# A change to a kernel

A Trainium2 kernel in Tile for eight cores. Each change is traced through the code before it is run; then its result is given, and at the end why.

## The inputs

From the reference program:

~~~python
D_MODEL = 1024
BATCH = 1
SEQ = 256
DEPTH = 2
ROPE_THETA = 10000.0
LN_EPS = 1e-5
ATT_GROUPS = ((128, 1), (512, 4), (2048, 16))
ATT_HEADS_PER_GROUP = 4
ATT_HEADS = ATT_HEADS_PER_GROUP * len(ATT_GROUPS)
ATT_HEAD_DIM = 128
ATT_BLOCK = 128
ATT_OUT = ATT_HEADS_PER_GROUP * ATT_HEAD_DIM
LRU_WIDTH = D_MODEL
LRU_BLOCKS = 16
LRU_BLOCK_DIM = LRU_WIDTH // LRU_BLOCKS
CONV_WIDTH = 4
LRU_C = 8.0
RET_HEADS = 4
RET_DK = 256
RET_DV = 256
RET_CHUNK = 128
PEER_HEADS = 8
PEER_NKEYS = 128
PEER_EXPERTS = PEER_NKEYS * PEER_NKEYS
PEER_QDIM = 256
PEER_TOPK = 16
PEER_BLOCK = 128
DEEPNORM_ALPHA = (2 * DEPTH) ** 0.25
DEEPNORM_BETA = (8 * DEPTH) ** -0.25
IN_SPLITS = (ATT_HEADS * ATT_HEAD_DIM,) * 3 + (LRU_WIDTH,) * 2 + (RET_HEADS * RET_DK, RET_HEADS * RET_DK, RET_HEADS * RET_DV, RET_HEADS * RET_DV) + (D_MODEL,) * 3
D_IN = sum(IN_SPLITS)
BR_SPLITS = (ATT_OUT, LRU_WIDTH, RET_HEADS * RET_DV)
D_BR = sum(BR_SPLITS)
~~~

The reference program's inputs, by name, type and shape, before any split over the cores:

~~~text
x: bfloat16 [1, 256, 1024]
w_in: bfloat16 [2, 1024, 13824]
conv_w: bfloat16 [2, 4, 1024]
conv_b: bfloat16 [2, 1024]
lru_wa: bfloat16 [2, 16, 64, 64]
lru_ba: bfloat16 [2, 1024]
lru_wx: bfloat16 [2, 16, 64, 64]
lru_bx: bfloat16 [2, 1024]
lru_lambda: bfloat16 [2, 1024]
w_branch: bfloat16 [2, 2560, 1024]
w_out: bfloat16 [2, 1024, 1024]
ln1_g: bfloat16 [2, 1024]
ln1_b: bfloat16 [2, 1024]
peer_wq: bfloat16 [2, 1024, 2048]
peer_k1: bfloat16 [2, 8, 128, 128]
peer_k2: bfloat16 [2, 8, 128, 128]
peer_u: bfloat16 [2, 16384, 1024]
peer_v: bfloat16 [2, 16384, 1024]
ln2_g: bfloat16 [2, 1024]
ln2_b: bfloat16 [2, 1024]
~~~

## The kernel

This version passes the check below.

~~~python
import math
import numpy as np
import ml_dtypes
import concourse.bass as bass
from concourse import mybir
from concourse.kernels.custom_comms import mesh
dt = mybir.dt
BF, F32, U32 = dt.bfloat16, dt.float32, dt.uint32
AF = mybir.ActivationFunctionType
ALU = mybir.AluOpType
AX = mybir.AxisListType
ALPHA = 4.0 ** 0.25
EPS = 1e-5
GROUPS = [list(range(8))]
ALL8 = ("core_a", "core_b", "hbm")
def input_shard_spec():
    last = (None, ALL8)
    return {
        "conv_w": (None, None, ALL8), "conv_b": last, "lru_ba": last, "lru_bx": last, "lru_lambda": last,
        "lru_wa": (None, ALL8, None, None), "lru_wx": (None, ALL8, None, None),
        "w_branch": (None, None, ALL8), "w_out": (None, ALL8, None),
        "peer_wq": (None, None, ALL8), "peer_k1": (None, ALL8, None, None), "peer_k2": (None, ALL8, None, None),
        "peer_u": (None, ALL8, None), "peer_v": (None, ALL8, None),
    }
def _consts():
    t = np.arange(256, dtype=np.float64)
    inv_a = 10000.0 ** (-np.arange(0, 128, 2) / 128.0)
    ang = inv_a[:, None] * t[None]
    CA = np.concatenate([np.cos(ang), np.cos(ang)], 0)
    SA = np.concatenate([-np.sin(ang), np.sin(ang)], 0)
    inv_r = 10000.0 ** (-np.arange(0, 256, 2) / 256.0)
    angr = inv_r[:, None] * t[None]
    CR, SR = np.cos(angr), np.sin(angr)
    rot = np.zeros((128, 128))
    rot[(np.arange(128) + 64) % 128, np.arange(128)] = 1
    out = []
    p = np.arange(128)
    for c in range(8):
        s, h = c % 2, c // 2
        own = slice(s * 128, s * 128 + 128)
        q = s * 128 + p
        k = np.arange(256)
        d = q[:, None] - k[None]
        masks = [(d >= 0) & (d <= 128), (d >= 0) & (d % 4 == 0), (d >= 0) & (d % 16 == 0)]
        m = np.concatenate([np.where(x, 0.0, -1e30) for x in masks], 1)
        lg = math.log(1.0 - 2.0 ** (-5.0 - h))
        dm = []
        for jt in range(2):
            diff = q[None, :] - (jt * 128 + p)[:, None]
            dm.append(np.where(diff >= 0, np.exp(np.maximum(diff, 0) * lg), 0.0) / 16.0)
        dm = np.concatenate(dm, 1)
        out.append(np.concatenate([
            np.eye(128), rot, np.tile(np.arange(128.0), (128, 1)), CA, SA, CA[:, own], SA[:, own], CR, SR, CR[:, own], SR[:, own],
            m, dm], 1))
    return np.stack(out).astype(ml_dtypes.bfloat16)
def kernel(tc, ins, outs):
    nc = tc.nc
    V, S, P, T = nc.vector, nc.scalar, nc.gpsimd, nc.tensor
    pid = nc.sync.partition_id()
    pid_t = T.partition_id()
    pid_v = V.partition_id()
    cn = _consts()
    ncol = cn.shape[2]
    cdram = nc.inline_tensor(cn, name="consts")
    names = [("ident", 128), ("rot", 128), ("iota", 128), ("CA", 256), ("SA", 256), ("CAo", 128), ("SAo", 128), ("CR", 256), ("SR", 256),
             ("CRo", 128), ("SRo", 128), ("mask", 768), ("dm", 256)]
    def bcast(ap, dim, n):
        ap = ap.unsqueeze(dim)
        shp = list(ap.shape)
        shp[dim] = n
        return ap.broadcast_to(shp)
    with tc.manual_schedule(engines={mybir.EngineType.Activation, mybir.EngineType.PE, mybir.EngineType.SP}), tc.sbuf_pool(name="cst", bufs=1) as cp, tc.sbuf_pool(name="w", bufs=1) as wp, \
            tc.sbuf_pool(name="act", bufs=1) as ap_, tc.sbuf_pool(name="ov", bufs=1) as ov, \
            tc.psum_pool(name="ps", bufs=6) as pp, tc.psum_pool(name="tp", bufs=2) as tp:
        def psum(shape=None, dtype=F32):
            n = 512 if dtype == F32 else 1024
            return pp.tile([128, n], dtype, name="ps")
        def tpsum(dtype=F32):
            return tp.tile([128, 512 if dtype == F32 else 1024], dtype, name="tps")
        offs = {}
        top = {"M": 0, "P": 0}
        TAGS = {"r_kc256": "l_ix", "r_ks256": "l_a2", "ot0": "l_xc", "ot1": "a_kb", "xo0": "a_sm", "xo1": "tgm", "m_g": "a_sm", "yc_all": "xtc"}
        def size(shape, dtype):
            n = 1
            for v in shape[1:]:
                n *= v
            n *= 2 if dtype == BF else 4
            return -(-n // 32) * 32
        def reserve(ph, name, nbytes):
            offs[name] = top[ph]
            top[ph] += nbytes
        for n_, b_ in (("oh2_0", 2048), ("oh1_0", 2048), ("oh2_1", 2048), ("oh1_1", 2048), ("gs0", 4096), ("p_s0", 1024), ("p_s1", 1024),
                       ("p_s2", 1024), ("p_q0", 512), ("p_q1", 512), ("p_pkT0", 768), ("p_pkT1", 768), ("gs1", 4096), ("gr0", 4096),
                       ("gr1", 4096), ("gel", 8192)):
            reserve("P", n_, b_)
        offs["xtok"] = offs["gr1"]
        MSET = {"xtc", "tgm", "m_g", "m_b0", "m_b1", "ya", "ya_all", "yb_all", "yc_all"}
        def act(shape, dtype, name, bufs=1):
            if bufs == 1:
                ph = "P" if name[:2] in ("p_", "oh") or name in offs else "M" if name[:2] in ("a_", "r_", "l_") or name in MSET or name in TAGS else None
                if ph:
                    key = TAGS.get(name, name)
                    if key not in offs:
                        reserve(ph, key, size(shape, dtype))
                    return ov.tile(shape, dtype, name=name, offset=offs[key])
            return ap_.tile(shape, dtype, name=name, bufs=bufs)
        def coll(out, in_, stream=None, **kw):
            mesh.tile_mesh_einops_device(tc, out, in_, replica_groups=GROUPS, stream=stream, **kw)
        x2 = ins["x"][:].rearrange("o (a p) d -> p (o a) d", p=128)
        xtok = act([128, 2, 1024], BF, "xtok")
        cst = cp.tile([128, ncol], BF, name="cst")
        c_ = {}
        off = 0
        for n, w in names:
            c_[n] = cst[:, off:off + w]
            off += w
        ident = c_["ident"]
        recent, depth = [], [2]
        def gate(ap):
            g = cp.tile([1, 8], ap.dtype, name="gate", bufs=4)
            nc.sync.dma_start(out=g[:], in_=ap)
        def load(out, in_, probe):
            if len(recent) >= depth[0]:
                gate(recent[-depth[0]])
            nc.sync.dma_start(out=out, in_=in_)
            recent.append(probe)
        def load0(out, in_, probe):
            nc.sync.dma_start(out=out, in_=in_)
        def load_win(l, part):
            wv = ins["w_in"][l].rearrange("(k p) c -> p k c", p=128)
            j128 = (pid // 2) * 128
            j256 = (pid // 2) * 256
            spec = {"ak": [(j128 + 1536 + g * 512, 128) for g in range(3)], "aq": [(j128 + g * 512, 128) for g in range(3)],
                    "av": [(j128 + 3072 + g * 512, 128) for g in range(3)], "rk": [(j256 + 7680, 256)], "rq": [(j256 + 6656, 256)],
                    "rv": [(j256 + 8704, 256)], "rg": [(j256 + 9728, 256)], "lx": [(pid * 128 + 4608, 128)],
                    "lg": [(pid * 128 + 5632, 128)], "g": [(pid * 128 + 10752 + i * 1024, 128) for i in range(3)]}
            for name in part:
                tot = sum(w for _, w in spec[name])
                t = wp.tile([128, 8, tot], BF, name="w_" + name)
                o = 0
                for base, w in spec[name]:
                    dma = load if l else load0
                    dma(t[:, :, o:o + w], wv[:, :, bass.ds(base, w)], t[0:1, 0, o:o + 8])
                    o += w
                W[name] = t
        def load_post(l, part):
            for name in part:
                if name == "wo":
                    t = wp.tile([128, 1024], BF, name=name)
                    (load if l else load0)(t[:], ins["w_out"][l], t[0:1, 0:8])
                else:
                    n, c = {"wb": (20, 128), "wq": (8, 256)}[name]
                    t = wp.tile([128, n, c], BF, name=name)
                    (load if l or name == "wq" else load0)(t[:], ins[{"wb": "w_branch", "wq": "peer_wq"}[name]][l].rearrange("(k p) c -> p k c", p=128), t[0:1, 0, 0:8])
                W[name] = t
        vt = wp.tile([128, 16, 1024], BF, name="vt")
        def load_uv(which, l, qs):
            for q in qs:
                load(vt[:, q * 2:q * 2 + 2, :], ins[which][l, q * 256:(q + 1) * 256, :].rearrange("(e p) d -> p e d", p=128),
                     vt[0:1, q * 2, 0:8])
        ut = wp.tile([128, 16, 8, 128], BF, name="ut")
        UT = [ut[:, e] for e in range(16)]
        def trans_u(es):
            for e in es:
                pt = tpsum(BF)
                for k in range(8):
                    T.transpose(pt[:, k * 128:(k + 1) * 128], vt[:, e, k * 128:(k + 1) * 128], ident)
                dst = UT[e].rearrange("p k t -> p (k t)")
                if e % 2:
                    S.copy(dst, pt[:])
                else:
                    V.tensor_copy(dst, pt[:])
        W = {}
        csrc = cdram[bass.ds(pid, 1)].rearrange("o p c -> p (o c)")
        nc.sync.dma_start(out=xtok[:], in_=x2)
        nc.sync.dma_start(out=cst[:, 0:384], in_=csrc[:, 0:384])
        prow = cp.tile([80, 128], BF, name="prow")
        S.dma_start(out=prow[0:8, :], in_=ins["conv_w"][:].rearrange("l w c -> (l w) c"))
        for i, n in enumerate(["conv_b", "lru_ba", "lru_bx", "lru_lambda"]):
            S.dma_start(out=prow[8 + 2 * i:10 + 2 * i, :], in_=ins[n][:])
        for i, n in enumerate(["ln1_g", "ln1_b", "ln2_g", "ln2_b"]):
            S.dma_start(out=prow[16 + 16 * i:32 + 16 * i, :], in_=ins[n][:].rearrange("l (k c) -> (l k) c", c=128))
        load_win(0, ["lx", "ak"])
        bd = cp.tile([128, 2, 2, 128], BF, name="bd")
        P.memset(bd[:], 0.0)
        for i, n in enumerate(["lru_wa", "lru_wx"]):
            for g in range(2):
                P.dma_start(out=bd[g * 64:g * 64 + 64, :, i, g * 64:g * 64 + 64], in_=ins[n][:, g].rearrange("l i o -> i l o"))
        kraw = cp.tile([128, 2, 2, 128], BF, name="kraw")
        for i, n in enumerate(["peer_k1", "peer_k2"]):
            P.dma_start(out=kraw[:, :, i, :], in_=ins[n][:, 0].rearrange("l k c -> k l c"))
        load_win(0, ["rk"])
        nc.sync.dma_start(out=cst[:, 384:], in_=csrc[:, 384:])
        load_win(0, ["aq", "rq", "av", "rv", "rg", "lg"])
        load_post(0, ["wb"])
        load_win(0, ["g"])
        load_post(0, ["wo"])
        TB = 8
        one = cp.tile([128, 128], BF, name="one")
        V.memset(one[:], 1.0 / 1024)
        epst = cp.tile([128, 2], F32, name="epst")
        V.memset(epst[:, 0:1], EPS)
        V.memset(epst[:, 1:2], 1.0)
        iotaM = cp.tile([128, 128, TB], BF, name="iotaM")
        P.tensor_copy(iotaM[:], bcast(c_["iota"], 2, TB))
        iotaU = cp.tile([128, 128], U32, name="iotaU")
        P.tensor_copy(iotaU[:], c_["iota"])
        prm = cp.tile([128, 80], F32, name="prm")
        hb = cp.tile([128, 2, 4], F32, name="hb")
        spl = cp.tile([128, 2], F32, name="spl")
        kT = cp.tile([128, 2, 2, 128], BF, name="kT")
        def new_xt():
            return act([128, 2, 8, 8, 16], BF, "xT", bufs=2)
        def new_xres(h):
            return act([128, 8, 16], F32, f"xres{h}", bufs=2)
        xT = new_xt()
        for a in range(2):
            pst = psum(dtype=BF)
            for k in range(8):
                T.transpose(pst[:, k * 128:(k + 1) * 128], xtok[:, a, k * 128:(k + 1) * 128], ident)
            src = pst[:].rearrange("p (k r t) -> p r k t", k=8, r=8)
            if a:
                S.copy(xT[:, a], src)
            else:
                V.tensor_copy(xT[:, a], src)
        xres = [new_xres(0), new_xres(1)]
        def setup_params():
            pst = tpsum(BF)
            T.transpose(pst[:, 0:80], prow[:], ident[0:80, 0:80])
            V.tensor_copy(prm[:], pst[:, 0:80])
            for l in range(2):
                S.activation(spl[:, l:l + 1], prm[:, 14 + l:15 + l], AF.Softplus, scale=-1.0)
            for l in range(2):
                V.tensor_scalar(out=hb[:, l, 0:1], in0=prm[:, 10 + l:11 + l], scalar1=0.5, scalar2=None, op0=ALU.mult)
                V.tensor_scalar(out=hb[:, l, 1:2], in0=prm[:, 12 + l:13 + l], scalar1=0.5, scalar2=None, op0=ALU.mult)
                V.tensor_scalar(out=hb[:, l, 2:3], in0=spl[:, l:l + 1], scalar1=-4.0, scalar2=None, op0=ALU.mult)
                V.tensor_scalar(out=hb[:, l, 3:4], in0=spl[:, l:l + 1], scalar1=4.0, scalar2=None, op0=ALU.mult)
        def setup_rest(xT):
            for a in range(2):
                V.tensor_copy(xres[a][:], xT[:, a, bass.ds(pid_v, 1), :, :].rearrange("p o k t -> p (o k) t"))
            pst = tpsum(BF)
            for l in range(2):
                for i in range(2):
                    T.transpose(pst[:, (l * 2 + i) * 128:(l * 2 + i + 1) * 128], kraw[:, l, i, :], ident)
            S.copy(kT[:].rearrange("p a b c -> p (a b c)"), pst[:, 0:512])
        def lnset():
            S.preload_act_table_set("natural_log_exp_and_others")
        def rs_send(h, psA, psB, scale):
            yp = act([128, 8, 8, 16], BF, f"yp{h}")
            ypv = yp[:].rearrange("p s k t -> p k s t")
            S.activation(ypv[:, 0:4], psA[:].rearrange("p (k s t) -> p k s t", k=4, s=8), AF.Copy, scale=scale)
            V.tensor_scalar(out=ypv[:, 4:8], in0=psB[:].rearrange("p (k s t) -> p k s t", k=4, s=8), scalar1=scale, scalar2=None, op0=ALU.mult)
            yr = act([128, 8, 128], BF, f"yr{h}")
            coll(yr[:], yp[:].rearrange("p s k t -> p s (k t)"), stream=f"s{h}", rearrange="R p S f -> S p R f")
            return yr
        class Norm:
            def __init__(m, l, n, res):
                m.l, m.n, m.res = l, n, res
                m.yr, m.ps, m.y, m.yb, m.st, m.d, m.xb, m.new = ({} for _ in range(8))
            def sum(m, h):
                m.ps[h] = tpsum()
                for r in range(8):
                    T.matmul(m.ps[h][:, 0:128], lhsT=ident, rhs=m.yr[h][:, r, :], start=r == 0, stop=r == 7)
            def mk_y(m, h):
                m.y[h] = y = act([128, 8, 16], F32, f"y{h}")
                m.yb[h] = yb = act([128, 2, 8, 16], BF, f"lnyb{h}")
                yv = m.ps[h][:, 0:128].rearrange("p (k t) -> p k t", k=8)
                V.scalar_tensor_tensor(out=yb[:, 0], in0=m.res[h][:], scalar=ALPHA, in1=yv, op0=ALU.mult, op1=ALU.add)
                S.activation(yb[:, 1], yb[:, 0], AF.Square)
                V.scalar_tensor_tensor(out=y[:], in0=m.res[h][:], scalar=ALPHA, in1=yv, op0=ALU.mult, op1=ALU.add)
            def mm(m, h):
                ps = tpsum()
                for k in range(8):
                    T.matmul(ps[:, 0:32], lhsT=one[:], rhs=m.yb[h][:, :, k, :], start=k == 0, stop=k == 7)
                m.ps[h] = ps
            def stats(m, h):
                ps = m.ps[h]
                m.st[h] = st = act([128, 4, 16], F32, f"lnst{h}")
                V.tensor_copy(st[:, 0, :], ps[:, 0:16])
                V.tensor_tensor(out=st[:, 1, :], in0=st[:, 0, :], in1=st[:, 0, :], op=ALU.mult)
                V.tensor_tensor(out=st[:, 2, :], in0=ps[:, 16:32], in1=st[:, 1, :], op=ALU.subtract)
                V.tensor_scalar(out=st[:, 2, :], in0=st[:, 2, :], scalar1=0.0, scalar2=EPS, op0=ALU.max, op1=ALU.add)
                S.activation(st[:, 3, :], st[:, 2, :], AF.Ln)
                S.activation(st[:, 3, :], st[:, 3, :], AF.Exp, scale=-0.5)
            def norm(m, h):
                n, l, st = m.n, m.l, m.st[h]
                g = bcast(prm[:, 16 + n * 16 + l * 8:24 + n * 16 + l * 8], 2, 16)
                b = bcast(prm[:, 32 + n * 16 + l * 8:40 + n * 16 + l * 8], 2, 16)
                m.d[h] = d = act([128, 8, 16], F32, f"lnd{h}")
                V.tensor_tensor(out=d[:], in0=m.y[h][:], in1=bcast(st[:, 0, :], 1, 8), op=ALU.subtract)
                V.tensor_tensor(out=d[:], in0=d[:], in1=g, op=ALU.mult)
                V.tensor_tensor(out=d[:], in0=d[:], in1=bcast(st[:, 3, :], 1, 8), op=ALU.mult)
                m.xb[h] = xb = act([128, 8, 16], BF, f"lnxb{h}")
                V.tensor_tensor(out=xb[:], in0=d[:], in1=b, op=ALU.add)
            def residual(m, h):
                n, l = m.n, m.l
                m.new[h] = new_xres(h)
                V.tensor_tensor(out=m.new[h][:], in0=m.d[h][:], in1=bcast(prm[:, 32 + n * 16 + l * 8:40 + n * 16 + l * 8], 2, 16), op=ALU.add)
        def ag_x(xTn, h, xb):
            coll(xTn[:, h].rearrange("p r k t -> p r (k t)"), xb[:].rearrange("p k t -> p (k t)"), stream=f"s{h}", repeat="R p f -> S p R f")
        def xrhs(xT, h, k):
            return xT[:, :, :, k, :].rearrange("p h r t -> p (h r) t") if h == 2 else xT[:, h, :, k, :]
        def tok(h):
            return slice(0, 256) if h == 2 else slice(h * 128, h * 128 + 128)
        def projT(out, w, col, xT, h):
            for k in range(8):
                T.matmul(out, lhsT=w[:, k, col:col + 128], rhs=xrhs(xT, h, k), start=k == 0, stop=k == 7)
        def xown_rhs(xT, k):
            return xT[:, bass.ds(pid_t % 2, 1), :, k, :].rearrange("p o r t -> p (o r) t")
        def xown_ap(xtc, k):
            return xtc[:, bass.ds(pid_t % 2, 1), k, :].rearrange("p o t -> p (o t)")
        class Mix:
            def __init__(m, l, xT):
                m.l, m.xT = l, xT
                m.lxp = act([128, 259], F32, "l_xp")
                m.xc = act([128, 256], F32, "l_xc")
                m.xcb = act([128, 256], BF, "l_xcb")
                m.kb = act([128, 3, 256], BF, "a_kb")
                m.kt1 = act([128, 3, 256], BF, "a_kt1")
                m.kt2 = act([128, 3, 256], BF, "a_kt2")
                m.kr = act([128, 3, 256], BF, "a_kr")
                m.rkb = act([128, 2, 256], BF, "r_kb")
                m.rkr = act([128, 2, 256], BF, "r_ko")
                m.av = act([128, 2, 384], BF, "a_v")
                m.rv = act([128, 2, 256], BF, "r_v")
                V.memset(m.lxp[:, 0:3], 0.0)
                m.xtc = act([128, 2, 8, 128], BF, "xtc")
            def xcopy(m, h):
                V.tensor_copy(m.xtc[:, h].rearrange("p k (r t) -> p r k t", r=8), m.xT[:, h])
            def lx(m, h):
                ps = psum()
                sl = tok(h)
                n = sl.stop - sl.start
                projT(ps[:, 0:n], W["lx"], 0, m.xT, h)
                S.copy(m.lxp[:, 3 + sl.start:3 + sl.stop], ps[:, 0:n])
            def conv(m, h):
                l, sl = m.l, tok(h)
                cw = lambda w: prm[:, l * 4 + w:l * 4 + w + 1]
                V.tensor_scalar(out=m.xc[:, sl], in0=m.lxp[:, sl.start:sl.stop], scalar1=cw(0), scalar2=prm[:, 8 + l:9 + l], op0=ALU.mult, op1=ALU.add)
                for w in range(1, 4):
                    V.scalar_tensor_tensor(out=m.xc[:, sl], in0=m.lxp[:, sl.start + w:sl.stop + w], scalar=cw(w), in1=m.xc[:, sl], op0=ALU.mult, op1=ALU.add)
                V.tensor_copy(m.xcb[:, sl], m.xc[:, sl])
            def ak(m, h):
                sl = tok(h)
                n = sl.stop - sl.start
                for g0, ng in (((0, 2), (2, 1)) if h == 2 else ((0, 3),)):
                    ps = psum()
                    for g in range(ng):
                        projT(ps[:, g * n:(g + 1) * n], W["ak"], (g0 + g) * 128, m.xT, h)
                    S.copy(m.kb[:, g0:g0 + ng, sl], ps[:, 0:ng * n].rearrange("p (g t) -> p g t", g=ng))
            def ak_rope(m, h):
                sl = tok(h)
                n = sl.stop - sl.start
                V.tensor_tensor(out=m.kt1[:, :, sl], in0=m.kb[:, :, sl], in1=bcast(c_["CA"][:, sl], 1, 3), op=ALU.mult)
                for g0, ng in (((0, 2), (2, 1)) if h == 2 else ((0, 3),)):
                    ps = psum()
                    T.matmul(ps[:, 0:ng * n], lhsT=c_["rot"], rhs=m.kb[:, g0:g0 + ng, sl], start=True, stop=True)
                    V.tensor_tensor(out=m.kt2[:, g0:g0 + ng, sl], in0=ps[:, 0:ng * n].rearrange("p (g t) -> p g t", g=ng), in1=bcast(c_["SA"][:, sl], 1, ng), op=ALU.mult)
                V.tensor_tensor(out=m.kr[:, :, sl], in0=m.kt1[:, :, sl], in1=m.kt2[:, :, sl], op=ALU.add)
            def rk(m, h):
                sl = tok(h)
                n = sl.stop - sl.start
                ps = psum()
                for u in range(2):
                    projT(ps[:, u * n:(u + 1) * n], W["rk"], u * 128, m.xT, h)
                S.copy(m.rkb[:, :, sl], ps[:, 0:2 * n].rearrange("p (u t) -> p u t", u=2))
            def rope2(m, o, src, c, s, nm):
                n = list(c.shape)[1]
                a = act([128, 2, n], BF, f"{nm}c{n}")
                b = act([128, 2, n], BF, f"{nm}s{n}")
                V.tensor_tensor(out=a[:], in0=src, in1=bcast(c, 1, 2), op=ALU.mult)
                V.tensor_tensor(out=b[:], in0=src, in1=bcast(s, 1, 2), op=ALU.mult)
                V.tensor_tensor(out=o[:, 0, :], in0=a[:, 0, :], in1=b[:, 1, :], op=ALU.subtract)
                V.tensor_tensor(out=o[:, 1, :], in0=b[:, 0, :], in1=a[:, 1, :], op=ALU.add)
            def rk_rope(m, h):
                sl = tok(h)
                m.rope2(m.rkr[:, :, sl], m.rkb[:, :, sl], c_["CR"][:, sl], c_["SR"][:, sl], "r_k")
            def vals(m, h):
                ps = psum()
                for k in range(8):
                    T.matmul(ps[:, 0:384], lhsT=m.xtc[:, h, k, :], rhs=W["av"][:, k, :], start=k == 0, stop=k == 7)
                S.copy(m.av[:, h, :], ps[:, 0:384])
            def rvals(m, h):
                ps = psum()
                for k in range(8):
                    T.matmul(ps[:, 0:256], lhsT=m.xtc[:, h, k, :], rhs=W["rv"][:, k, :], start=k == 0, stop=k == 7)
                S.copy(m.rv[:, h, :], ps[:, 0:256])
            def gproj(m):
                m.psr = psum()
                for i in range(2):
                    T.matmul(m.psr[:, i * 256:(i + 1) * 256], lhsT=bd[:, m.l, i, :], rhs=m.xcb[:], start=True, stop=True)
            def gates(m):
                hbl = lambda i: hb[:, m.l, i:i + 1]
                m.th = act([128, 2, 256], F32, "l_th")
                for i in range(2):
                    S.activation(m.th[:, i, :], m.psr[:, i * 256:(i + 1) * 256], AF.Tanh, scale=0.5, bias=hbl(i))
                m.la = act([128, 256], F32, "l_a")
                S.activation(m.la[:], m.th[:, 0, :], AF.Exp, scale=hbl(2), bias=hbl(2))
                m.tn = act([128, 256], F32, "l_tn")
                S.activation(m.tn[:], m.th[:, 0, :], AF.Tanh, scale=hbl(3), bias=hbl(3))
            def aq(m):
                m.qb = act([128, 3, 128], BF, "a_qb")
                m.psq = psum()
                for g in range(3):
                    for k in range(8):
                        T.matmul(m.psq[:, g * 128:(g + 1) * 128], lhsT=W["aq"][:, k, g * 128:(g + 1) * 128], rhs=xown_rhs(m.xT, k), start=k == 0, stop=k == 7)
                S.copy(m.qb[:].rearrange("p g t -> p (g t)"), m.psq[:, 0:384])
            def aq_rope(m):
                qt1 = act([128, 3, 128], BF, "a_qt1")
                qt2 = act([128, 3, 128], BF, "a_qt2")
                m.qr = act([128, 3, 128], BF, "a_qr")
                ps = psum()
                T.matmul(ps[:, 0:384], lhsT=c_["rot"], rhs=m.qb[:].rearrange("p g t -> p (g t)"), start=True, stop=True)
                V.tensor_tensor(out=qt1[:], in0=m.qb[:], in1=bcast(c_["CAo"], 1, 3), op=ALU.mult)
                V.tensor_tensor(out=qt2[:], in0=ps[:, 0:384].rearrange("p (g t) -> p g t", g=3), in1=bcast(c_["SAo"], 1, 3), op=ALU.mult)
                V.tensor_tensor(out=m.qr[:], in0=qt1[:], in1=qt2[:], op=ALU.add)
            def rq(m):
                m.rqb = act([128, 2, 128], BF, "r_qb")
                ps = psum()
                for u in range(2):
                    for k in range(8):
                        T.matmul(ps[:, u * 128:(u + 1) * 128], lhsT=W["rq"][:, k, u * 128:(u + 1) * 128], rhs=xown_rhs(m.xT, k), start=k == 0, stop=k == 7)
                S.copy(m.rqb[:].rearrange("p u t -> p (u t)"), ps[:, 0:256])
            def rq_rope(m):
                m.rqr = act([128, 2, 128], BF, "r_qo")
                m.rope2(m.rqr, m.rqb[:], c_["CRo"], c_["SRo"], "r_q")
            def mask(m):
                m.pss = [psum(), psum()]
                T.matmul(m.pss[0][:], lhsT=ident, rhs=c_["mask"][:, 0:512], start=True, stop=False)
                T.matmul(m.pss[1][:, 0:256], lhsT=ident, rhs=c_["mask"][:, 512:768], start=True, stop=False)
            def scores(m):
                pss = m.pss
                for g in range(3):
                    T.matmul(pss[g // 2][:, (g % 2) * 256:(g % 2 + 1) * 256], lhsT=m.qr[:, g, :], rhs=m.kr[:, g, :], start=False, stop=g > 0)
            def smax(m):
                m.mx = mx = act([128, 8], F32, "a_mx")
                V.reduce_max(out=mx[:, 0:1], in_=m.pss[0][:], axis=AX.X)
                V.reduce_max(out=mx[:, 1:2], in_=m.pss[1][:, 0:256], axis=AX.X)
                sc = 128.0 ** -0.5
                V.tensor_scalar(out=mx[:, 2:3], in0=mx[:, 0:1], scalar1=mx[:, 1:2], scalar2=-sc, op0=ALU.max, op1=ALU.mult)
                m.pb = act([128, 768], BF, "a_p")
                S.activation(m.pb[:, 0:512], m.pss[0][:], AF.Exp, bias=mx[:, 2:3], scale=sc, accum_out=mx[:, 3:4])
                S.activation(m.pb[:, 512:768], m.pss[1][:, 0:256], AF.Exp, bias=mx[:, 2:3], scale=sc, accum_out=mx[:, 4:5])
            def pnorm(m):
                mx = m.mx
                V.tensor_tensor(out=mx[:, 5:6], in0=mx[:, 3:4], in1=mx[:, 4:5], op=ALU.add)
                V.reciprocal(mx[:, 6:7], mx[:, 5:6])
                V.tensor_scalar(out=m.pb[:], in0=m.pb[:], scalar1=mx[:, 6:7], scalar2=None, op0=ALU.mult)
            def recur1(m):
                m.a2 = a2 = act([128, 256], F32, "l_a2")
                V.tensor_tensor(out=a2[:], in0=m.la[:], in1=m.la[:], op=ALU.mult)
                V.scalar_tensor_tensor(out=a2[:], in0=a2[:], scalar=1.0, in1=m.tn[:], op0=ALU.add, op1=ALU.mult)
                V.tensor_scalar(out=a2[:], in0=a2[:], scalar1=1e-18, scalar2=None, op0=ALU.max)
                m.sq = act([128, 256], F32, "l_sq")
                S.activation(m.sq[:], a2[:], AF.Ln)
                S.activation(m.sq[:], m.sq[:], AF.Exp, scale=0.5)
                m.ix = act([128, 256], F32, "l_ix")
                V.scalar_tensor_tensor(out=m.ix[:], in0=m.th[:, 1, :], scalar=1.0, in1=m.xc[:], op0=ALU.add, op1=ALU.mult)
            def recur2(m):
                V.scalar_tensor_tensor(out=m.ix[:], in0=m.ix[:], scalar=0.5, in1=m.sq[:], op0=ALU.mult, op1=ALU.mult)
                m.hh = act([128, 256], F32, "l_h")
                V.tensor_tensor_scan(out=m.hh[:], data0=m.la[:], data1=m.ix[:], initial=0.0, op0=ALU.mult, op1=ALU.add)
            def rscores(m):
                ps = psum()
                for jt in range(2):
                    for u in range(2):
                        T.matmul(ps[:, jt * 128:(jt + 1) * 128], lhsT=m.rkr[:, u, jt * 128:(jt + 1) * 128], rhs=m.rqr[:, u, :], start=u == 0, stop=u == 1)
                m.rp = act([128, 256], BF, "r_p")
                V.tensor_tensor(out=m.rp[:], in0=ps[:, 0:256], in1=c_["dm"], op=ALU.mult)
            def attn_t(m):
                pst = psum(dtype=BF)
                for i in range(6):
                    T.transpose(pst[:, i * 128:(i + 1) * 128], m.pb[:, i * 128:(i + 1) * 128], ident)
                m.pT = act([128, 768], BF, "a_pT")
                V.tensor_copy(m.pT[:], pst[:, 0:768])
            def attn_o(m):
                psy = psum()
                for i in range(6):
                    g, kt = i // 2, i % 2
                    T.matmul(psy[:, 0:128], lhsT=m.av[:, kt, g * 128:(g + 1) * 128], rhs=m.pT[:, i * 128:(i + 1) * 128], start=i == 0, stop=i == 5)
                ya = act([128, 128], BF, "ya")
                V.tensor_copy(ya[:], psy[:, 0:128])
                m.ya_all = act([128, 8, 128], BF, "ya_all")
                coll(m.ya_all[:], ya[:], stream="s0", repeat="R p f -> S p R f")
            def rgate(m):
                m.psg = psum()
                for k in range(8):
                    T.matmul(m.psg[:, 0:256], lhsT=xown_ap(m.xtc, k), rhs=W["rg"][:, k, :], start=k == 0, stop=k == 7)
            def ret_o(m):
                m.pso = pso = psum()
                for jt in range(2):
                    T.matmul(pso[:, 0:256], lhsT=m.rp[:, jt * 128:(jt + 1) * 128], rhs=m.rv[:, jt, :], start=jt == 0, stop=jt == 1)
                bst = act([128, 6], F32, "r_bst")
                V.bn_stats(bst[:], pso[:, 0:256])
                m.mv = mv = act([128, 4], F32, "r_mv")
                V.bn_aggr(mv[:, 0:2], bst[:])
                S.activation(mv[:, 2:3], mv[:, 1:2], AF.Ln, bias=epst[:, 0:1])
                S.activation(mv[:, 3:4], mv[:, 2:3], AF.Exp, scale=-0.5)
            def ret_z(m):
                m.zr = act([128, 256], F32, "r_z")
                V.tensor_scalar(out=m.zr[:], in0=m.pso[:, 0:256], scalar1=m.mv[:, 0:1], scalar2=m.mv[:, 3:4], op0=ALU.subtract, op1=ALU.mult)
            def silu(m):
                thg = act([128, 256], F32, "r_thg")
                S.activation(thg[:], m.psg[:, 0:256], AF.Tanh, scale=0.5)
                V.scalar_tensor_tensor(out=thg[:], in0=thg[:], scalar=1.0, in1=m.psg[:, 0:256], op0=ALU.add, op1=ALU.mult)
                m.yc = act([128, 256], BF, "r_yc")
                V.scalar_tensor_tensor(out=m.yc[:], in0=m.zr[:], scalar=0.5, in1=thg[:], op0=ALU.mult, op1=ALU.mult)
            def send_c(m):
                pst = psum(dtype=BF)
                for u in range(2):
                    T.transpose(pst[:, u * 128:(u + 1) * 128], m.yc[:, u * 128:(u + 1) * 128], ident)
                ycT = act([128, 256], BF, "r_ycT")
                V.tensor_copy(ycT[:], pst[:, 0:256])
                m.yc_all = act([128, 8, 256], BF, "yc_all")
                coll(m.yc_all[:], ycT[:], stream="s2", repeat="R p f -> S p R f")
            def lgproj(m, h):
                m.gb = getattr(m, "gb", {})
                m.gb[h] = psum()
                projT(m.gb[h][:, 0:128], W["lg"], 0, m.xT, h)
            def mgproj(m, h):
                for i in range(3):
                    projT(m.gb[h][:, (i + 1) * 128:(i + 2) * 128], W["g"], i * 128, m.xT, h)
            def lgate(m):
                gl = act([128, 256], F32, "l_gl")
                for h in range(2):
                    S.activation(gl[:, tok(h)], m.gb[h][:, 0:128], AF.Gelu)
                yb = act([128, 256], BF, "l_yb")
                V.tensor_tensor(out=yb[:], in0=m.hh[:], in1=gl[:], op=ALU.mult)
                m.yb_all = act([128, 8, 256], BF, "yb_all")
                coll(m.yb_all[:], yb[:], stream="s1", repeat="R p f -> S p R f")
            def mgate(m, h):
                if h == 0:
                    m.tg = act([128, 2, 3, 128], F32, "tgm")
                S.activation(m.tg[:, h], m.gb[h][:, 128:512].rearrange("p (i t) -> p i t", i=3), AF.Tanh, scale=0.5)
            def merge_a(m):
                m.psm = [psum(), psum()]
                for h in range(2):
                    for j in range(4):
                        T.matmul(m.psm[h][:, 0:128], lhsT=W["wb"][:, j, :], rhs=m.ya_all[:, 2 * j + h, :], start=j == 0, stop=j == 3)
            def merge_b(m):
                for h in range(2):
                    for j in range(8):
                        T.matmul(m.psm[h][:, 128:256], lhsT=W["wb"][:, 4 + j, :], rhs=m.yb_all[:, j, h * 128:(h + 1) * 128], start=j == 0, stop=j == 7)
                m.mg = act([128, 3, 256], F32, "m_g")
                for h in range(2):
                    sl = slice(h * 128, h * 128 + 128)
                    V.scalar_tensor_tensor(out=m.mg[:, 0:2, sl], in0=m.tg[:, h, 0:2], scalar=1.0, in1=m.psm[h][:, 0:256].rearrange("p (i t) -> p i t", i=2), op0=ALU.add, op1=ALU.mult)
                V.tensor_tensor(out=m.mg[:, 0, :], in0=m.mg[:, 0, :], in1=m.mg[:, 1, :], op=ALU.add)
            def merge_c(m, hh):
                wb = W["wb"]
                sl = slice(hh * 128, hh * 128 + 128)
                for j in range(8):
                    h, u = j // 2, j % 2
                    T.matmul(m.psm[hh][:, 256:384], lhsT=wb[:, 12 + j, :], rhs=m.yc_all[:, 2 * h + hh, u * 128:(u + 1) * 128], start=j == 0, stop=j == 7)
                V.scalar_tensor_tensor(out=m.mg[:, 2, sl], in0=m.tg[:, hh, 2], scalar=1.0, in1=m.psm[hh][:, 256:384], op0=ALU.add, op1=ALU.mult)
                m.mb = getattr(m, "mb", {})
                m.mb[hh] = mb = act([128, 128], BF, f"m_b{hh}")
                V.tensor_tensor(out=mb[:], in0=m.mg[:, 0, sl], in1=m.mg[:, 2, sl], op=ALU.add)
            def wout(m, h):
                mb = m.mb[h]
                pA, pB = psum(), psum()
                for k in range(8):
                    T.matmul((pA if k < 4 else pB)[:, (k % 4) * 128:(k % 4 + 1) * 128], lhsT=W["wo"][:, k * 128:(k + 1) * 128], rhs=mb[:], start=True, stop=True)
                return rs_send(h, pA, pB, 0.5)
        RECT = ((0, 1, 16), (1, 3, 8), (4, 12, 3))
        NC = sum(na * nb for _, na, nb in RECT)
        class Peer:
            def __init__(m, l, x1):
                m.l, m.x1 = l, x1
                m.gel = act([128, 2, 16, 128], BF, "gel")
                m.pps = {}
                m.pr, m.gs, m.gr = [None, None], [None, None], [None, None]
                m.pk, m.scs, m.qT, m.oo, m.py = {}, {}, {}, {}, {}
            def q(m, h):
                ps = tpsum()
                for u in range(2):
                    projT(ps[:, u * 128:(u + 1) * 128], W["wq"], u * 128, m.x1, h)
                m.qT[h] = act([128, 2, 128], BF, f"p_q{h}")
                S.copy(m.qT[h][:].rearrange("p u t -> p (u t)"), ps[:, 0:256])
            def sc(m, h):
                ps = tpsum()
                for u in range(2):
                    T.matmul(ps[:, u * 128:(u + 1) * 128], lhsT=m.qT[h][:, u, :], rhs=kT[:, m.l, u, :], start=True, stop=True)
                m.scs[h] = act([128, 2, 128], F32, f"p_s{h}")
                V.scalar_tensor_tensor(out=m.scs[h][:].bitcast(U32), in0=ps[:, 0:256].rearrange("p (r k) -> p r k", r=2).bitcast(U32), scalar=0xFFFFFF80,
                                       in1=bcast(iotaU[:], 1, 2), op0=ALU.bitwise_and, op1=ALU.bitwise_or)
            def pre(m, b, h):
                if b not in m.pps:
                    m.pps[b] = psum()
                sl = tok(h)
                for i in range(2):
                    projT(m.pps[b][:, i * 256 + sl.start:i * 256 + sl.stop], UT[b * 2 + i], 0, m.x1, h)
            def gelu(m, b):
                S.activation(m.gel[:, :, b * 2:b * 2 + 2, :].rearrange("p h e t -> p e h t"), m.pps[b][:].rearrange("p (e h t) -> p e h t", e=2, h=2), AF.Gelu)
            def route(m, h):
                scs = m.scs[h]
                sc2 = act([128, 2, 128], F32, "p_s2")
                v16 = act([128, 2, 16], F32, "p_v")
                i16 = act([128, 2, 16], U32, "p_i")
                vs = act([128, 2, 16], F32, "p_vs")
                cand = act([128, NC], F32, "p_c")
                cand2 = act([128, NC], F32, "p_c2")
                idt = act([128, NC], U32, "p_id")
                cv = act([128, 16], F32, "p_cv")
                cvt = act([128, 16], F32, "p_cvt")
                ab = act([128, 2, 16], U32, "p_ab")
                m.pk[h] = pk = act([128, 3, 16], BF, f"p_pk{h}")
                sm4 = act([128, 4], F32, "p_sm")
                ge = act([128, 16], F32, "p_g")
                for u in range(2):
                    V.max(v16[:, u, 0:8], scs[:, u, :])
                for u in range(2):
                    V.match_replace(out=sc2[:, u, :], in_to_replace=v16[:, u, 0:8], in_values=scs[:, u, :], imm_value=-3e38)
                for u in range(2):
                    V.max(v16[:, u, 8:16], sc2[:, u, :])
                V.tensor_scalar(out=i16[:, 0, :], in0=v16[:, 0, :].bitcast(U32), scalar1=127, scalar2=7, op0=ALU.bitwise_and, op1=ALU.logical_shift_left)
                V.tensor_scalar(out=vs[:, 0, :], in0=v16[:, 0, :], scalar1=v16[:, 0, 0:1], scalar2=-1.0, op0=ALU.subtract, op1=ALU.add)
                V.tensor_scalar(out=i16[:, 1, :], in0=v16[:, 1, :].bitcast(U32), scalar1=127, scalar2=None, op0=ALU.bitwise_and)
                V.tensor_scalar(out=vs[:, 1, :], in0=v16[:, 1, :], scalar1=v16[:, 1, 0:1], scalar2=None, op0=ALU.subtract)
                for t, src, op in ((idt, i16, ALU.bitwise_or), (cand, vs, ALU.add)):
                    off = 0
                    for a0, na, nb in RECT:
                        V.tensor_tensor(out=t[:, off:off + na * nb].rearrange("p (a b) -> p a b", a=na), in0=bcast(src[:, 0, a0:a0 + na], 2, nb),
                                        in1=bcast(src[:, 1, 0:nb], 1, na), op=op)
                        off += na * nb
                V.scalar_tensor_tensor(out=cand[:].bitcast(U32), in0=cand[:].bitcast(U32), scalar=0xFFFFC000, in1=idt[:],
                                       op0=ALU.bitwise_and, op1=ALU.bitwise_or)
                V.max(cv[:, 0:8], cand[:])
                V.match_replace(out=cand2[:], in_to_replace=cv[:, 0:8], in_values=cand[:], imm_value=-3e38)
                V.max(cv[:, 8:16], cand2[:])
                V.tensor_scalar(out=cvt[:].bitcast(U32), in0=cv[:].bitcast(U32), scalar1=0xFFFFC000, scalar2=None, op0=ALU.bitwise_and)
                S.activation(ge[:], cvt[:], AF.Exp, bias=epst[:, 1:2], accum_out=sm4[:, 1:2])
                V.tensor_scalar(out=ab[:, 0, :], in0=cv[:].bitcast(U32), scalar1=0x3FFF, scalar2=7, op0=ALU.bitwise_and, op1=ALU.logical_shift_right)
                V.tensor_scalar(out=ab[:, 1, :], in0=cv[:].bitcast(U32), scalar1=127, scalar2=None, op0=ALU.bitwise_and)
                V.tensor_copy(pk[:, 0:2, :], ab[:])
                V.reciprocal(sm4[:, 2:3], sm4[:, 1:2])
                V.tensor_scalar(out=pk[:, 2, :], in0=ge[:], scalar1=sm4[:, 2:3], scalar2=None, op0=ALU.mult)
            def send_r(m, h):
                pkT = act([16, 3, 128], BF, f"p_pkT{h}")
                pst = tpsum(BF)
                for f in range(3):
                    T.transpose(pst[0:16, f * 128:(f + 1) * 128], m.pk[h][:, f, :], ident)
                S.copy(pkT[:].rearrange("p f t -> p (f t)"), pst[0:16, 0:384])
                m.pr[h] = act([128, 3, 16], BF, f"p_all{h}")
                coll(m.pr[h][:], pkT[:], stream=f"s{h}", rearrange="R k f (S t) -> S (R k) f t")
            def build(m, h, tb):
                pr = m.pr[h]
                if m.gs[h] is None:
                    m.gs[h] = act([128, 8, 16, 16], BF, f"gs{h}")
                tsl = slice(tb * TB, (tb + 1) * TB)
                o2 = act([128, 128, TB], BF, f"oh2_{tb}")
                o1 = act([128, 128, TB], BF, f"oh1_{tb}")
                V.tensor_tensor(out=o2[:], in0=iotaM[:], in1=bcast(pr[:, 1, tsl], 1, 128), op=ALU.is_equal)
                V.tensor_tensor(out=o1[:], in0=iotaM[:], in1=bcast(pr[:, 0, tsl], 1, 128), op=ALU.is_equal)
                V.tensor_tensor(out=o1[:], in0=o1[:], in1=bcast(pr[:, 2, tsl], 1, 128), op=ALU.mult)
                m.oo[h, tb] = (o1, o2)
            def build_mm(m, h, tb):
                o1, o2 = m.oo[h, tb]
                gsv = m.gs[h][:].rearrange("p s i t -> p (s i) t")
                for q in range(TB // 4):
                    ps = tpsum()
                    for i in range(4):
                        tl = q * 4 + i
                        T.matmul(ps[:, i * 128:(i + 1) * 128], lhsT=o2[:, :, tl], rhs=o1[:, :, tl], start=True, stop=True)
                    S.copy(gsv[:, :, tb * TB + q * 4:tb * TB + q * 4 + 4], ps[:].rearrange("p (t i) -> p i t", t=4))
            def send_g(m, h):
                gs = m.gs[h]
                m.gr[h] = act([128, 8, 16, 16], BF, f"gr{h}")
                coll(m.gr[h][:].rearrange("p r i t -> p r (i t)"), gs[:].rearrange("p s i t -> p s (i t)"), stream=f"s{h}", rearrange="R p S f -> S p R f")
            def gating(m, h, e4):
                gv = m.gel[:, h, e4 * 4:e4 * 4 + 4, :].rearrange("p e (r t) -> p e r t", r=8)
                V.tensor_tensor(out=gv, in0=gv, in1=m.gr[h][:, :, e4 * 4:e4 * 4 + 4, :].rearrange("p r e t -> p e r t"), op=ALU.mult)
            def vmm(m, h, es):
                if es[0] == 0:
                    m.py[h] = (psum(), psum())
                for e in es:
                    for d in range(8):
                        T.matmul(m.py[h][d // 4][:, (d % 4) * 128:(d % 4 + 1) * 128], lhsT=vt[:, e, d * 128:(d + 1) * 128], rhs=m.gel[:, h, e, :],
                                 start=e == 0 and d % 4 == 0, stop=e == 15 and d % 4 == 3)
        def lnset():
            S.preload_act_table_set("natural_log_exp_and_others")
        order = (
            "0.lx.2 0.params 0.conv.2 0.ak.2 0.gproj 0.gates 0.rk.2 0.ak_rope.2 0.rk_rope.2 0.xcopy.0 0.xcopy.1 0.aq 0.aq_rope 0.mask 0.rq 0.scores "
            "0.smax 0.rq_rope 0.rscores 0.vals.0 0.vals.1 0.lnset 0.pnorm 0.recur1 0.rvals.0 0.rvals.1 0.attn_t 0.ret_o 0.attn_o 0.rgate 0.recur2 0.ret_z "
            "0.lgproj.0 0.lgproj.1 0.lgate 0.mgproj.0 0.silu 0.mgproj.1 0.send_c 0.mgate.0 0.mgate.1 0.lnset 0.rest 0.gate_yc 0.u.0 0.u.1 0.u.2 0.u.3 "
            "0.u.4 0.u.5 0.u.6 0.u.7 0.post.wq 0.tr.0 0.tr.1 0.merge_a 0.merge_b 0.merge_c.0 0.merge_c.1 0.wout.0 0.wout.1 0.tr.2 0.tr.3 0.tr.4 0.sum.0.0 "
            "0.mk_y.0.0 0.mm.0.0 0.stats.0.0 0.norm.0.0 0.send_x.0.0 0.tr.5 0.sum.0.1 0.mk_y.0.1 0.mm.0.1 0.stats.0.1 0.norm.0.1 0.tr.10 0.tr.11 0.tr.12 "
            "0.send_x.0.1 0.tr.6 0.tr.7 0.tr.8 0.tr.9 0.residual.0.0 0.residual.0.1 0.peer 0.q.0 0.pre.0.0 0.sc.0 0.q.1 0.route.0 0.pre.0.1 0.sc.1 "
            "0.tr.13 0.tr.14 0.tr.15 0.pre.1.2 0.pre.2.2 0.pre.3.2 0.send_r.0 0.route.1 0.v.1 0.v.2 0.v.3 0.v.4 0.v.5 0.v.6 0.v.7 0.depth.3 1.win.lx "
            "1.win.ak 1.win.rk 1.win.av 0.v.0 1.win.rv 1.win.aq 1.win.rq 1.depth.1 1.win.lg 1.win.g 1.win.rg 1.depth.2 0.pre.4.2 0.send_r.1 0.pre.5.2 "
            "0.gelu.0 0.gelu.1 0.gelu.2 0.build.0.0 0.build.0.1 0.build_mm.0.0 0.gelu.3 0.build_mm.0.1 0.send_g.0 0.pre.6.2 0.gelu.4 0.gelu.5 0.pre.7.2 "
            "0.build.1.0 0.build.1.1 0.gelu.6 0.gelu.7 0.lnset 0.gating.0.0 0.gating.0.1 0.gating.0.2 0.gating.0.3 0.build_mm.1.0 0.build_mm.1.1 "
            "0.send_g.1 0.vmm.0.0.8 0.vmm.0.8.16 0.rs.0 0.gating.1.0 0.gating.1.1 0.gating.1.2 0.gating.1.3 0.vmm.1.0.7 0.sum.2.0 0.mk_y.2.0 0.mm.2.0 "
            "0.stats.2.0 0.norm.2.0 0.vmm.1.7.12 0.vmm.1.12.16 0.send_x.2.0 0.rs.1 0.residual.2.0 1.mix 1.lx.0 1.ak.0 1.xcopy.0 1.rk.0 0.sum.2.1 "
            "0.mk_y.2.1 0.mm.2.1 0.stats.2.1 0.norm.2.1 0.send_x.2.1 0.residual.2.1 1.u.0 1.u.1 1.u.2 1.u.3 1.u.4 1.u.5 1.u.6 1.u.7 1.post.wb 1.post.wo "
            "1.post.wq 1.conv.0 1.vals.0 1.rvals.0 1.ak_rope.0 1.rk_rope.0 1.lgproj.0 1.mgproj.0 1.lx.1 1.conv.1 1.aq 1.ak.1 1.xcopy.1 1.aq_rope 1.mask "
            "1.rq 1.rk.1 1.ak_rope.1 1.gproj 1.scores 1.rq_rope 1.smax 1.gates 1.rk_rope.1 1.tr.0 1.rscores 1.vals.1 1.lnset 1.pnorm 1.recur1 1.rvals.1 "
            "1.attn_t 1.tr.1 1.ret_o 1.attn_o 1.rgate 1.recur2 1.ret_z 1.tr.2 1.lgproj.1 1.lgate 1.tr.3 1.silu 1.mgproj.1 1.send_c 1.mgate.0 1.tr.4 "
            "1.mgate.1 1.tr.5 1.lnset 1.tr.6 1.tr.7 1.merge_a 1.merge_b 1.merge_c.0 1.merge_c.1 1.wout.0 1.wout.1 1.tr.8 1.tr.9 1.tr.10 1.sum.0.0 "
            "1.mk_y.0.0 1.mm.0.0 1.stats.0.0 1.norm.0.0 1.send_x.0.0 1.tr.11 1.sum.0.1 1.mk_y.0.1 1.mm.0.1 1.stats.0.1 1.norm.0.1 1.send_x.0.1 1.tr.12 "
            "1.tr.13 1.tr.14 1.tr.15 1.warm.8 1.residual.0.0 1.residual.0.1 1.peer 1.q.0 1.pre.0.0 1.sc.0 1.q.1 1.route.0 1.pre.0.1 1.sc.1 1.pre.1.2 "
            "1.pre.2.2 1.pre.3.2 1.send_r.0 1.route.1 1.v.0 1.v.1 1.v.2 1.v.3 1.v.4 1.v.5 1.v.6 1.v.7 1.pre.4.2 1.send_r.1 1.pre.5.2 1.gelu.0 1.gelu.1 "
            "1.gelu.2 1.pre.6.2 1.build.0.0 1.build.0.1 1.build_mm.0.0 1.gelu.3 1.build_mm.0.1 1.send_g.0 1.gelu.4 1.gelu.5 1.pre.7.2 1.build.1.0 "
            "1.build.1.1 1.gelu.6 1.gelu.7 1.lnset 1.gating.0.0 1.gating.0.1 1.gating.0.2 1.gating.0.3 1.build_mm.1.0 1.build_mm.1.1 1.send_g.1 "
            "1.vmm.0.0.8 1.vmm.0.8.16 1.rs.0 1.gating.1.0 1.gating.1.1 1.gating.1.2 1.gating.1.3 1.vmm.1.0.7 1.sum.2.0 1.mk_y.2.0 1.mm.2.0 1.stats.2.0 "
            "1.norm.2.0 1.vmm.1.7.12 1.vmm.1.12.16 1.rs.1 1.out.0 1.sum.2.1 1.mk_y.2.1 1.mm.2.1 1.stats.2.1 1.norm.2.1 1.out.1 ")
        mixs, pes, norms = {0: Mix(0, xT)}, {}, {0: {}, 1: {}}
        norms[0][0] = Norm(0, 0, xres)
        xts = {}
        def warm(n):
            ps = tpsum()
            for _ in range(n):
                T.matmul(ps[:, 0:128], lhsT=ident, rhs=ident, start=True, stop=True)
        def new_mix(l):
            mixs[l] = Mix(l, xts[l - 1, 2])
        def new_peer(l):
            pes[l] = Peer(l, xts[l, 0])
        def set_depth(d):
            depth[0] = d
        def rs2(l, h):
            if 2 not in norms[l]:
                norms[l][2] = Norm(l, 2, norms[l][0].new)
            norms[l][2].yr[h] = rs_send(h, *pes[l].py[h], 1.0)
        def send_x(l, n, h):
            if (l, n) not in xts:
                xts[l, n] = new_xt()
            ag_x(xts[l, n], h, norms[l][n].xb[h])
        def norm_for(l, n):
            if n not in norms[l]:
                norms[l][n] = Norm(l, n, norms[l - 1][2].new)
            return norms[l][n]
        def out_a(h, xb):
            pst = tpsum(BF)
            for k in range(8):
                T.transpose(pst[0:16, k * 128:(k + 1) * 128], xb[:, k, :], ident)
            xo = act([16, 1024], BF, f"xo{h}")
            S.copy(xo[:, 0:512], pst[0:16, 0:512])
            V.tensor_copy(xo[:, 512:1024], pst[0:16, 512:1024])
            ot = act([128, 1024], BF, f"ot{h}")
            coll(ot[:], xo[:], stream=f"s{h}", repeat="R t f -> S (R t) f")
            nc.sync.dma_start(out=outs[0][0, h * 128:(h + 1) * 128, :], in_=ot[:])
        def do(step):
            l, name, *a = step.split(".")
            l = int(l)
            raw, a = a, [int(v) if v.isdigit() else v for v in a]
            if name in ("lx", "conv", "ak", "ak_rope", "rk", "rk_rope", "xcopy", "gproj", "gates", "aq", "aq_rope", "mask", "rq", "rq_rope",
                        "scores", "smax", "rscores", "vals", "rvals", "pnorm", "recur1", "recur2", "attn_t", "attn_o", "ret_o", "ret_z",
                        "rgate", "lgproj", "lgate", "mgproj", "silu", "send_c", "mgate", "merge_a", "merge_b", "merge_c"):
                getattr(mixs[l], name)(*a)
            elif name in ("q", "sc", "pre", "gelu", "route", "send_r", "build", "build_mm", "send_g", "gating"):
                getattr(pes[l], name)(*a)
            elif name == "vmm":
                pes[l].vmm(a[0], range(a[1], a[2]))
            elif name in ("sum", "mk_y", "mm", "stats", "norm", "residual"):
                getattr(norm_for(l, a[0]), name)(a[1])
            elif name == "send_x":
                send_x(l, *a)
            elif name == "wout":
                norm_for(l, 0).yr[a[0]] = mixs[l].wout(a[0])
            elif name == "rs":
                rs2(l, a[0])
            elif name == "mix":
                new_mix(l)
            elif name == "peer":
                new_peer(l)
            elif name == "tr":
                trans_u(a)
            elif name == "lnset":
                lnset()
            elif name == "warm":
                warm(a[0])
            elif name == "params":
                setup_params()
            elif name == "rest":
                setup_rest(mixs[0].xT)
            elif name == "win":
                load_win(l, a)
            elif name == "post":
                load_post(l, a)
            elif name == "u":
                load_uv("peer_u", l, a)
            elif name == "v":
                load_uv("peer_v", l, a)
            elif name == "depth":
                set_depth(a[0])
            elif name == "gate_yc":
                gate(mixs[l].yc[0:1, 0:8])
            elif name == "gate_g":
                gate(pes[l].gel[0:1, a[0], a[1], 0:8])
            elif name == "out":
                out_a(a[0], norms[l][2].xb[a[0]])
            else:
                raise ValueError(step)
        for step in order.split():
            do(step)
~~~

## The check

Each version is built for the chip and then run in the instruction-level simulator with its race detector on. The run must end, and the outputs must be finite and agree with the reference within bounds. A version can fail by a data race, a semaphore race, a deadlock, NaN or inf, wrong values, a read of memory that it has not written, or a refusal by the build. The simulator fills memory that was never written with NaN and refuses most reads of bytes that still belong to an earlier tile. Tile gives a tile its slot at its first write; tiles of one tag take their slots in the order in which the code first writes them, while other ready work may be reordered; a deadlock over slots is found when the kernel is built.

## Change 1, to the kernel above

~~~diff
--- before.py
+++ after.py
@@ -688,9 +688,9 @@
             "0.send_x.0.1 0.tr.6 0.tr.7 0.tr.8 0.tr.9 0.residual.0.0 0.residual.0.1 0.peer 0.q.0 0.pre.0.0 0.sc.0 0.q.1 0.route.0 0.pre.0.1 0.sc.1 "
             "0.tr.13 0.tr.14 0.tr.15 0.pre.1.2 0.pre.2.2 0.pre.3.2 0.send_r.0 0.route.1 0.v.1 0.v.2 0.v.3 0.v.4 0.v.5 0.v.6 0.v.7 0.depth.3 1.win.lx "
             "1.win.ak 1.win.rk 1.win.av 0.v.0 1.win.rv 1.win.aq 1.win.rq 1.depth.1 1.win.lg 1.win.g 1.win.rg 1.depth.2 0.pre.4.2 0.send_r.1 0.pre.5.2 "
-            "0.gelu.0 0.gelu.1 0.gelu.2 0.build.0.0 0.build.0.1 0.build_mm.0.0 0.gelu.3 0.build_mm.0.1 0.send_g.0 0.pre.6.2 0.gelu.4 0.gelu.5 0.pre.7.2 "
-            "0.build.1.0 0.build.1.1 0.gelu.6 0.gelu.7 0.lnset 0.gating.0.0 0.gating.0.1 0.gating.0.2 0.gating.0.3 0.build_mm.1.0 0.build_mm.1.1 "
-            "0.send_g.1 0.vmm.0.0.8 0.vmm.0.8.16 0.rs.0 0.gating.1.0 0.gating.1.1 0.gating.1.2 0.gating.1.3 0.vmm.1.0.7 0.sum.2.0 0.mk_y.2.0 0.mm.2.0 "
+            "0.gelu.0 0.gelu.1 0.gelu.2 0.build.0.0 0.build.0.1 0.build_mm.0.0 0.gelu.3 0.send_g.0 0.pre.6.2 0.gelu.4 0.gelu.5 0.pre.7.2 0.build.1.0 "
+            "0.build.1.1 0.gelu.6 0.gelu.7 0.lnset 0.gating.0.0 0.gating.0.1 0.gating.0.2 0.gating.0.3 0.build_mm.1.0 0.build_mm.1.1 0.send_g.1 "
+            "0.vmm.0.0.8 0.vmm.0.8.16 0.rs.0 0.gating.1.0 0.gating.1.1 0.build_mm.0.1 0.gating.1.2 0.gating.1.3 0.vmm.1.0.7 0.sum.2.0 0.mk_y.2.0 0.mm.2.0 "
             "0.stats.2.0 0.norm.2.0 0.vmm.1.7.12 0.vmm.1.12.16 0.send_x.2.0 0.rs.1 0.residual.2.0 1.mix 1.lx.0 1.ak.0 1.xcopy.0 1.rk.0 0.sum.2.1 "
             "0.mk_y.2.1 0.mm.2.1 0.stats.2.1 0.norm.2.1 0.send_x.2.1 0.residual.2.1 1.u.0 1.u.1 1.u.2 1.u.3 1.u.4 1.u.5 1.u.6 1.u.7 1.post.wb 1.post.wo "
             "1.post.wq 1.conv.0 1.vals.0 1.rvals.0 1.ak_rope.0 1.rk_rope.0 1.lgproj.0 1.mgproj.0 1.lx.1 1.conv.1 1.aq 1.ak.1 1.xcopy.1 1.aq_rope 1.mask "
~~~

### Trace

1. The diff has one hunk, in `order`, and only layer 0 changes.
   - `0.build_mm.0.1` leaves its place between `0.gelu.3` and `0.send_g.0`.
   - `0.build_mm.0.1` reappears between `0.gating.1.1` and `0.gating.1.2`. The rest of the hunk is re-wrapping.
   - Touched: tiles `oh1_1`, `oh2_1` (reads), `gs0` columns t = 8..15 (writes), two `tps` PSUM tiles, and the PE and Activation queues. No shape or semaphore line changes.

2. What the moved step does. `build_mm(0, 1)` takes `o1, o2 = m.oo[h, tb]`, the tiles stored by `build(0, 1)`. For q = 0 it runs four matmuls with tl = 0..3 and copies to `gsv[:, :, 8:12]`; for q = 1, tl = 4..7 and `gsv[:, :, 12:16]`. The operands are bf16 in SBUF, output goes to PSUM, and ScalarE evacuates it. Each `tps` tile is 512 fp32, one bank. Engine legality is unchanged.

3. Who else uses the `oh` tiles? `build` calls `act([128, 128, TB], BF, f"oh2_{tb}")`, with no h in the name. Each is 128 × 8 × 2 = 2048 bytes at a fixed offset: `oh2_0` 0, `oh1_0` 2048, `oh2_1` 4096, `oh1_1` 6144. So `build(1, 1)` makes new tiles on the very bytes of `build(0, 1)`'s tiles at 4096 and 6144. Python's `m.oo[0, 1]` still names the old ones.

4. New order of the relevant steps: `build.0.0`, `build.0.1`, `build_mm.0.0`, `send_g.0`, `build.1.0`, `build.1.1`, `gating.0.*`, `build_mm.1.0`, `build_mm.1.1`, `send_g.1`, `vmm.0.*`, `rs.0`, `gating.1.0`, `gating.1.1`, `build_mm.0.1`.

5. Does `build.1.0` get its space? Old `oh2_0`/`oh1_0` have their last readers in `build_mm.0.0`, eight matmuls already ahead on PE. They are released, and the new tiles at 0 and 2048 can be written. This place closes.

6. Does `build.1.1` get its space? Its first write, `V.tensor_tensor(out=o2[:], ...)` at 4096, needs the old `oh2_1` released. A release depends on every accessor of the tile, and the accessors now include the matmuls of the moved `build_mm.0.1`. So VectorE's write waits for PE to pass those matmuls.

7. Can PE reach them? `manual_schedule(engines={... Activation, ... PE, ... SP})` keeps PE in written order, and the Trainium skill's TensorE page says matmuls start and complete in program order. Ahead of `build_mm.0.1` on PE stands `build_mm.1.1`, whose `lhsT=o2[:, :, tl]` and `rhs=o1[:, :, tl]` read the new tiles that `build.1.1` writes.

8. The cycle, then: the `build.1.1` write waits for release of old `oh2_1`; the release waits for the `build_mm.0.1` matmuls; those sit behind `build_mm.1.1` on PE; that reads what `build.1.1` writes. Could VectorE reordering break it? VectorE is outside the manual set, but moving other Vector work forward removes no edge of the cycle. No second slot exists, since pool `ov` is opened with `bufs=1`, and `offs[name]` fixes that slot's address. The cycle stands on every schedule.

9. Second place: `send_g.0` reads `gs[:].rearrange("p s i t -> p s (i t)")`, all 16 t. `build_mm.0.0` writes only t = 0..7. Who writes t = 8..15 before the send? Nobody now. `gs0` lies at 8192..12288 of `ov`; summing the M reservations puts `a_kr` at 7200..8736, `r_kb` to 9760, `r_ko` to 10784 and `a_v` to 12320 there. Half of `gs0` would be read while unwritten and over bytes last used by mixer tiles. That is a separate fault, of the read-before-write kind, but it needs the kernel to run.

10. Downstream: `gr0` would carry those halves into `gating.0.*` and `vmm.0.*`. The late write to `gs0` after the send is a write-after-read on a live tile, which Tile orders. The two added `tps` tiles come after earlier ones that release through ScalarE copies ahead in its queue, so they add no further cycle.

11. Weighing: the slot cycle through `oh2_1` and `oh1_1` is certain and is found when the kernel is built, before any simulation. The unwritten half of `gs0` would be met only at run time. The forecast is a deadlock, with the unwritten read as the alternative should the overwrite not be held back.

Verdict before the run: it deadlocks (chance of passing: 2 in 100).

### Result

The version deadlocked.

~~~text
concourse.bass_interp.DeadlockException: Deadlock detected!
Tile oh2_1_1424 (needed by I-1426, InstTensorTensor from kernel.py::653) is waiting for a slot of tag 'offset=4096 bytes=2048 bufs=1 align_bytes=32' of pool 'ov' (bufs=1); all of that tag's slots are held by oh2_1_1357.
Tile oh1_1_1425 (needed by I-1427, InstTensorTensor from kernel.py::654) is waiting for a slot of tag 'offset=6144 bytes=2048 bufs=1 align_bytes=32' of pool 'ov' (bufs=1); all of that tag's slots are held by oh1_1_1358.
If the tiles on a line above must be live at the same time, raise bufs= for their tag or give some of them another tag.
If tiles on the same bytes must be live at the same time, give one of them other bytes, for example with offset= or a larger ring window.
Core 0, ins I-1428, InstTensorTensor from kernel.py::655 deadlocked waiting for instruction I-1427, InstTensorTensor from kernel.py::654 to complete in instruction I-1428
Core 0, ins I-1449, InstMatmult from kernel.py::664 deadlocked waiting for instruction I-1426, InstTensorTensor from kernel.py::653 to complete in instruction I-1449
Core 0, ins I-1449, InstMatmult from kernel.py::664 deadlocked waiting for instruction I-1428, InstTensorTensor from kernel.py::655 to complete in instruction I-1449
Core 0, ins I-1450, InstMatmult from kernel.py::664 deadlocked waiting for instruction I-1426, InstTensorTensor from kernel.py::653 to complete in instruction I-1450
Core 0, ins I-1450, InstMatmult from kernel.py::664 deadlocked waiting for instruction I-1428, InstTensorTensor from kernel.py::655 to complete in instruction I-1450
Core 0, ins I-1450, InstMatmult from kernel.py::664 deadlocked waiting for instruction I-1449, InstMatmult from kernel.py::664 to start in instruction I-1450
Core 0, ins I-1451, InstMatmult from kernel.py::664 deadlocked waiting for instruction I-1450, InstMatmult from kernel.py::664 to start in instruction I-1451
Core 0, ins I-1451, InstMatmult from kernel.py::664 deadlocked wait
~~~

## Why change 1 failed

Another version passed the same check. Against the failing version:

~~~diff
--- before.py
+++ after.py
@@ -688,9 +688,9 @@
             "0.send_x.0.1 0.tr.6 0.tr.7 0.tr.8 0.tr.9 0.residual.0.0 0.residual.0.1 0.peer 0.q.0 0.pre.0.0 0.sc.0 0.q.1 0.route.0 0.pre.0.1 0.sc.1 "
             "0.tr.13 0.tr.14 0.tr.15 0.pre.1.2 0.pre.2.2 0.pre.3.2 0.send_r.0 0.route.1 0.v.1 0.v.2 0.v.3 0.v.4 0.v.5 0.v.6 0.v.7 0.depth.3 1.win.lx "
             "1.win.ak 1.win.rk 1.win.av 0.v.0 1.win.rv 1.win.aq 1.win.rq 1.depth.1 1.win.lg 1.win.g 1.win.rg 1.depth.2 0.pre.4.2 0.send_r.1 0.pre.5.2 "
-            "0.gelu.0 0.gelu.1 0.gelu.2 0.build.0.0 0.build.0.1 0.build_mm.0.0 0.gelu.3 0.send_g.0 0.pre.6.2 0.gelu.4 0.gelu.5 0.pre.7.2 0.build.1.0 "
-            "0.build.1.1 0.gelu.6 0.gelu.7 0.lnset 0.gating.0.0 0.gating.0.1 0.gating.0.2 0.gating.0.3 0.build_mm.1.0 0.build_mm.1.1 0.send_g.1 "
-            "0.vmm.0.0.8 0.vmm.0.8.16 0.rs.0 0.gating.1.0 0.gating.1.1 0.build_mm.0.1 0.gating.1.2 0.gating.1.3 0.vmm.1.0.7 0.sum.2.0 0.mk_y.2.0 0.mm.2.0 "
+            "0.gelu.0 0.gelu.1 0.gelu.2 0.build.0.0 0.build.0.1 0.build_mm.0.0 0.gelu.3 0.build_mm.0.1 0.send_g.0 0.pre.6.2 0.gelu.4 0.gelu.5 0.pre.7.2 "
+            "0.build.1.0 0.build.1.1 0.gelu.6 0.gelu.7 0.lnset 0.gating.0.0 0.gating.0.1 0.gating.0.2 0.gating.0.3 0.build_mm.1.0 0.build_mm.1.1 "
+            "0.send_g.1 0.vmm.0.0.8 0.vmm.0.8.16 0.gating.1.2 0.gating.1.3 0.rs.0 0.gating.1.0 0.gating.1.1 0.vmm.1.0.7 0.sum.2.0 0.mk_y.2.0 0.mm.2.0 "
             "0.stats.2.0 0.norm.2.0 0.vmm.1.7.12 0.vmm.1.12.16 0.send_x.2.0 0.rs.1 0.residual.2.0 1.mix 1.lx.0 1.ak.0 1.xcopy.0 1.rk.0 0.sum.2.1 "
             "0.mk_y.2.1 0.mm.2.1 0.stats.2.1 0.norm.2.1 0.send_x.2.1 0.residual.2.1 1.u.0 1.u.1 1.u.2 1.u.3 1.u.4 1.u.5 1.u.6 1.u.7 1.post.wb 1.post.wo "
             "1.post.wq 1.conv.0 1.vals.0 1.rvals.0 1.ak_rope.0 1.rk_rope.0 1.lgproj.0 1.mgproj.0 1.lx.1 1.conv.1 1.aq 1.ak.1 1.xcopy.1 1.aq_rope 1.mask "
~~~

`build` names its one-hot tiles `f"oh2_{tb}"` and `f"oh1_{tb}"`, without `h`, so `build(0, 1)` and `build(1, 1)` share fixed bytes: offsets 4096 and 6144, one slot each.

The failing order puts `0.build_mm.0.1` after `0.build_mm.1.1`. The new `oh2_1_1424`, needed by I-1426, waits for the slot held by `oh2_1_1357`; `oh1_1_1425` waits likewise for `oh1_1_1358`. The old tiles are freed only after the matmuls of `build_mm.0.1`, which read them through `m.oo[0, 1]`.

PE is in `manual_schedule`, so those matmuls stand behind `build_mm.1.1`. Its matmul I-1449 waits for I-1426, which cannot get its slot, and for I-1428, which waits for I-1427, the write that needs the slot of `oh1_1_1425`. That closes the cycle. The printed message is cut off before naming the old tiles' readers; that link comes from the code.

The deciding rule is the slot rule in the message, with PE's written order from the code. The repair restores `0.build_mm.0.1` before `0.send_g.0`, ahead of `0.build.1.1`, as in the first passing kernel. The old tiles are then read before the new ones need their bytes: a cure. Its shift of `0.gating.1.2 0.gating.1.3` does not bear on this fault.

On a chip. The build stops while the instructions are being ordered, so no program exists and nothing reaches a chip.

The trace in hindsight. The forecast was right, by the real cause. Steps 6 to 8 decided it: release of the old `oh2_1`, PE order, and the read by `build_mm.1.1`. The message confirms the offsets 4096 and 6144 of step 3 and the single slot of step 8. Recounted, step 9's layout holds: `a_kr` 7200 to 8736, `r_kb` to 9760, `r_ko` to 10784, `a_v` to 12320, against `gs0` at 8192 to 12288.

Step 9's second fault, `send_g.0` reading t = 8..15 of `gs0` unwritten, was not run, since the build stopped first. The passing version lacks it: `0.build_mm.0.1` again precedes `0.send_g.0`.

To carry over. When a step that reads a tile is moved later in an engine's fixed order, check whether a tile on the same single-slot bytes is written before it, and whether that new tile's readers now stand ahead of the moved step on the same engine.
